# A change to a kernel

A Trainium2 kernel in Tile. Each change is traced through the code before it is run; then its result is given, and at the end why.

## The inputs

From the reference program:

~~~python
D_MODEL = 1024
BATCH = 1
SEQ = 256
DEPTH = 1
DEC_BATCH = 1
DEC_SEQ = 1024
PAST_LEN = 512
GRID_W = 64
HEAD_DIM_A = 64
WIDTH_A = D_MODEL
N_HEADS_A = WIDTH_A // (2 * HEAD_DIM_A)
HEAD_DIM_B = 64
WIDTH_B = D_MODEL
N_HEADS_B = WIDTH_B // HEAD_DIM_B
LORA_R = 64
D_MIX = WIDTH_A + WIDTH_B
D_SHIFT = 3 * WIDTH_B + 4 * LORA_R
D_IN = 4 * WIDTH_A + D_SHIFT + WIDTH_B
Q_BLOCK = 128
ROPE_BASE = 10000.0
NORM_EPS = 1e-6
SUBLN_EPS = 1e-5
LNX_EPS = 64e-5
kernel_name = 'hymba_diffattn_rwkv7_prefix_dit'
F32 = jnp.float32
_first_inputs = setup_inputs
_narrow_inputs = setup_inputs
~~~

The reference program's inputs, by name, type and shape:

~~~text
x_prompt: float32 [1, 256, 1024]
x_sample: float32 [1, 1024, 1024]
cache_k: float32 [1, 1, 512, 8, 2, 64]
cache_v: float32 [1, 1, 512, 8, 128]
state_rwkv: float32 [1, 1, 2, 16, 64, 64]
c: float32 [1, 1024]
c_ctx: float32 [1024]
norm_g: float32 [1, 1024]
w_ada: float32 [1, 1024, 3072]
b_ada: float32 [1, 3072]
w_in: float32 [1, 1024, 8448]
lam_q1: float32 [1, 64]
lam_k1: float32 [1, 64]
lam_q2: float32 [1, 64]
lam_k2: float32 [1, 64]
subln_g: float32 [1, 128]
shift_mu: float32 [1, 2, 3328]
decay_w0: float32 [1, 2, 1024]
decay_w2: float32 [1, 2, 64, 1024]
iclr_a0: float32 [1, 2, 1024]
iclr_a2: float32 [1, 2, 64, 1024]
k_k: float32 [1, 1024]
k_a: float32 [1, 1024]
r_k: float32 [1, 16, 64]
lnx_g: float32 [1, 1024]
lnx_b: float32 [1, 1024]
w_out: float32 [1, 2048, 1024]
final_g: float32 [1024]
~~~

## The kernel

This version passes the check below. Parts that the changes do not touch are left out, as marked.

~~~python
import math
from contextlib import ExitStack
import numpy as np
import concourse.bass as bass
import concourse.tile as tile
from concourse import mybir
from concourse._compat import with_exitstack
F32 = mybir.dt.float32
F32R = mybir.dt.float32r
AF = mybir.ActivationFunctionType
ALU = mybir.AluOpType
AX = mybir.AxisListType
PSUM = bass.MemoryType.PSUM
DRAM = bass.MemoryType.DRAM
P = 128
D = 1024
KD = D // P
TL = 1024
TP = 256
T = TL + TP
NT = T // P
# ... lines 22 to 24 left out
H = 8
HD = 64
HB = 16
LR = 64
CH = 32
SEG = 256
NC = SEG // CH
COL_Q, COL_K, COL_V, COL_GA = 0, D, 2 * D, 3 * D
COL_R, COL_KB, COL_VB, COL_LORA, COL_GB = 4 * D, 5 * D, 6 * D, 7 * D, 7 * D + 4 * LR
CHUNKS = ((0, 512), (512, 512), (1024, 256))
UP = T + 3
DECAY = math.exp(-0.5)
# ... lines 37 to 42 stand in the diff
    return t + 1 if t < TL else t + 2
@with_exitstack
def tile_kernel(ctx: ExitStack, tc: tile.TileContext, i: dict, o: dict, heads=H, phases=3):
    nc = tc.nc
    dram = ctx.enter_context(tc.tile_pool(name="dram", bufs=1, space=DRAM))
    kp = ctx.enter_context(tc.tile_pool(name="kp", bufs=1))
    s = {}
    def scratch(name, shape):
        s[name] = dram.tile(shape, F32, tag=name, name=name)
    scratch("qhi", [D, T])
    scratch("qlo", [D, T])
    scratch("khi", [D, NK])
# ... lines 55 to 62 stand in the diff
    scratch("n2", [HB, T])
    scratch("oT", [2 * D, T])
# ... lines 65 to 70 stand in the diff
    neglam = kp.tile([P, 1], F32, name="neglam")
    subg = kp.tile([P, 1], F32, name="subg")
    lnh = kp.tile([P, 2, 8], F32, name="lnh")
    with ExitStack() as p1:
        hp = p1.enter_context(tc.tile_pool(name="hp", bufs=1))
# ... lines 76 to 91 left out
        gs = hp.tile([P, KD, 2], F32, name="gs")
# ... lines 93 to 98 left out
        wp = p1.enter_context(tc.tile_pool(name="wp", bufs=2))
        psg = p1.enter_context(tc.tile_pool(name="psg", bufs=3, space=PSUM))
        with ExitStack() as p0:
            sp = p0.enter_context(tc.tile_pool(name="sp", bufs=1))
            xp = p0.enter_context(tc.tile_pool(name="xp", bufs=2))
            pst = p0.enter_context(tc.tile_pool(name="pst", bufs=2, space=PSUM))
# ... lines 105 to 174 left out
            ss = sp.tile([P, NT], F32, name="ss")
# ... lines 176 to 190 left out
                    pt = pst.tile([P, 512], F32, tag="pt", name=f"pt{g0}_{k}")
# ... lines 192 to 201 left out
        for dst, src, m, a in ((ka2[:, 0, :], "k_a", 0.5, 0.0), (ka2[:, 1, :], "k_a", -0.5, 1.0),
                               (lnh[:, 0, :], "lnx_g", 0.5, 0.0), (lnh[:, 1, :], "lnx_b", 0.5, 0.0)):
# ... lines 204 to 207 left out
        wcs = ap.tile([P, 8, 5, 2, NC], F32, name="wcs")
# ... lines 209 to 220 left out
            whi = wp.tile([P, KD, P], F32R, tag="whi", name=f"whi_{nm}")
            wlo = wp.tile([P, KD, P], F32R, tag="wlo", name=f"wlo_{nm}")
# ... lines 223 to 292 left out
            td = ap.tile([P, T], F32, tag="td", name=f"td{p}{d}")
# ... lines 294 to 324 left out
        def products(p, d, r, k, kn, wx, td, ta):
            st = -1 if d else 1
            for c0 in range(0, T // CH, NC):
                sg = c0 // NC
                it = 0 if sg == 4 else (4 - sg if d else 1 + sg)
                tk = slice(c0 * CH, (c0 + NC) * CH)
                v3 = lambda x: x[:, tk].rearrange("p (c t) -> p c t", t=CH)
                ra = ap.tile([P, NC, HD], F32, tag="ra", name=f"ra{p}{d}{c0}", bufs=2)
                bk = ap.tile([P, NC, HD], F32, tag="bk", name=f"bk{p}{d}{c0}", bufs=1)
                rv, av = ra[:, ::st, 0:CH], ra[:, ::st, CH:HD][:, :, ::st]
                kv, bv = bk[:, ::st, 0:CH], bk[:, ::st, CH:HD][:, :, ::st]
                wv_ = wx[:, c0:c0 + NC]
# ... lines 337 to 343 stand in the diff
                nc.gpsimd.tensor_tensor(ta[:, tk], ta[:, tk], k[:, tk], op=ALU.mult)
                nc.gpsimd.tensor_tensor(kv, v3(ta), v3(td), op=ALU.mult)
                km = ap.tile([P, NC, P], F32, tag="km", name=f"km{p}{d}{c0}", bufs=1)
# ... lines 347 to 352 left out
                pt = psm.tile([P, NC // 2, P], F32, tag="psm", name=f"ptk{p}{d}{c0}")
                for c in range(0, NC, 2):
                    nc.tensor.transpose(pt[:, c // 2, :], bk[:, c:c + 2], ident)
                for e in range(2):
# ... lines 357 to 363 stand in the diff
            yield padded(u)
            k = shift(u, COL_KB + p * P, f"k{p}")
# ... lines 366 to 394 left out
            kn = ap.tile([P, T], F32, tag="kn", name=f"kn{p}")
# ... lines 396 to 484 left out
        for n, (c0, gen, nm) in enumerate(plan):
# ... lines 486 to 493 left out
        nw = heads * 10
        for h in range(2):
            nc.sync.dma_start(s["wc"][:, 0:nw, h, :], wcs[64 * h:64 * h + 64, 0:heads].rearrange("r p i d c -> r (p i d) c"))
# ... lines 497 to 535 stand in the diff
        return SEG * (sg if d == 0 else 3 - sg)
    def rsq(x, scale, eps, nm):
        n = x.shape[1]
        r = wk.tile([P, 8], F32, tag="rsq", name=f"rsq{nm}", bufs=2)[:, 0:n]
        e = nc.gpsimd
        if scale != 1.0 or eps != 0.0:
            e.tensor_scalar(x, x, scale, eps, op0=ALU.mult, op1=ALU.add)
        e.tensor_tensor(r, x, nhalf[:, 0:n], op=ALU.pow)
        e.tensor_tensor(x, x, r, op=ALU.mult)
# ... lines 545 to 562 stand in the diff
        n = 32 * len(grp)
# ... lines 564 to 571 stand in the diff
        e = nc.gpsimd
        e.memset(tt[:n], 0.0)
        e.memset(tt.rearrange("p s t -> p (s t)")[:n, 0:CH * CH:CH + 1], 1.0)
        for t in range(CH - 1):
            j, w = t + 1, CH - 1 - t
            mv = tmp[:n, 0:j * w].rearrange("p (j w) -> p j w", w=w)
# ... lines 578 to 690 stand in the diff
                                    ident[0:64, 0:64])
            nc.scalar.copy(fo, px[0:64, 0:256].rearrange("p (d k) -> p d k", d=2))
# ... lines 693 to 737 stand in the diff
    def load_q(h, g):
        n0, n = QG[g]
        c = slice(n0, n0 + n)
# ... lines 741 to 746 left out
    def load_k(h, g):
# ... lines 748 to 753 left out
        src = s["khi"][h * P:(h + 1) * P, c].rearrange("(m r) k -> r m k", m=2)
# ... lines 755 to 758 left out
    def load_v(h, g):
        k0, n = KC[g]
        z = "s" if g == 3 else ""
        vk = ap.tile([P, n // P, P], F32, tag="vk" + z, name=f"vk_{h}_{g}", bufs=1 if g == 3 else 4)
# ... lines 763 to 795 stand in the diff
            q = qs[h, qb // 4][m].bitcast(F32R)
            rows = slice(64 * m, 64 * m + 64)
            qc = slice(qb % 4 * P, qb % 4 * P + P)
            kn = B["kn"]
            nk = len(B["ch"])
            ka, kl, _ = ks[h, B["ch"][c]]
# ... lines 802 to 806 left out
            nc.vector.tensor_scalar(pm[:, c * 512:c * 512 + kn], sc, -0.125, mn[:, c - 1:c] if c else None, op0=ALU.mult,
                                    op1=ALU.min, accum_out=mn[:, c:c + 1])
            if c < nk - 1:
# ... lines 810 to 820 stand in the diff
            nk = len(B["ch"])
            l = B["l"]
            b = qb % 4
            ns = 1 if nk == 1 else ES
# ... lines 825 to 830 left out
        def combine(n, c):
            B = st[n]
            v = slice(512 * c, 512 * c + B["kn"])
            a = B["p"][0][:, v]
            nc.vector.scalar_tensor_tensor(a, B["p"][1][:, v], B["cc"], a, op0=ALU.mult, op1=ALU.add)
        def trans(n, c):
# ... lines 837 to 859 stand in the diff
            nt = B["kn"] // P
            last = len(B["ch"]) - 1
            for t in range(nt):
                nc.tensor.matmul(po, B["aT"][c][:, t * P:(t + 1) * P], vk[:, t, :],
                                 start=(c == 0 and t == 0), stop=(c == last and t == nt - 1))
# ... lines 865 to 888 stand in the diff
            nc.gpsimd.tensor_tensor(f, f, sg, op=ALU.add)
# ... lines 890 to 905 stand in the diff
        for g in range(4):
# ... lines 907 to 911 left out
        for n in range(NB + 2):
# ... lines 913 to 916 left out
            if new:
                h, qb = blocks[n]
                nk = 1 if qb >= 8 else 3
                if qb % 4 == 0:
                    ob = ap.tile([P, 4, P], F32, tag="ob", name=f"ob{h}_{qb}", bufs=2)
                    l = ap.tile([P, 2, 4], F32, tag="l", name=f"l{h}_{qb}", bufs=2)
                    ss = ap.tile([P, 4], F32, tag="oss", name=f"oss{h}_{qb}", bufs=2)
                st[n] = {"ch": (3,) if qb >= 8 else (0, 1, 2), "kn": 256 if qb >= 8 else 512, "p": (pbuf[n % 2], pbuf[2]), "aT": [],
# ... lines 925 to 933 stand in the diff
                        load_v(h + 1, 0)
                    if qb == 5:
                        load_q(h + 1, 0)
# ... lines 937 to 959 stand in the diff
                yield cost
            for c in range(nk, kp_ - 1):
                combine(p, c + 1)
            if new and h + 1 < heads:
# ... lines 964 to 967 left out
                if qb == 9:
# ... lines 969 to 1056 stand in the diff
    nc.vector.tensor_scalar(x, x, scale, eps, op0=ALU.mult, op1=ALU.add)
    nc.scalar.activation(r, x, AF.Sqrt)
    nc.vector.reciprocal(r, r)
    nc.vector.tensor_tensor(x, x, r, op=ALU.mult)
# ... lines 1061 to 1112 stand in the diff
OUT = (("y_prompt", (1, TP, D)), ("y_sample", (1, TL, D)), ("new_k", (1, 1, TP, H, 2, HD)),
       ("new_v", (1, 1, TP, H, 2 * HD)), ("new_s", (1, 1, 2, HB, HD, HD)))
def constants():
    f = np.float32
    inv = (f(10000.0) ** (-np.arange(16, dtype=f) / f(16))).astype(f)
# ... lines 1118 to 1122 left out
        pos = (tok // HD if d < 32 else tok % HD).astype(f)
# ... lines 1124 to 1160 left out
~~~

## The check

Each version is built for the chip and then run in the instruction-level simulator with its race detector on. The run must end, and the outputs must be finite and agree with the reference within bounds. A version can fail by a data race, a semaphore race, a deadlock, NaN or inf, wrong values, a read of memory that it has not written, or a refusal by the build. The simulator fills memory that was never written with NaN and refuses most reads of bytes that still belong to an earlier tile. Tile gives a tile its slot at its first write; tiles of one tag take their slots in the order in which the code first writes them, while other ready work may be reordered; a deadlock over slots is found when the kernel is built.

## Change 1, to the kernel above

~~~diff
--- before.py
+++ after.py
@@ -37,6 +37,11 @@
 LAM_INIT = 0.2
 RATE = 1.0
 ES = 2
+TBUF = 3
+YBUF = 1
+NDEL = 6
+ODEL = 8
+PDEL = 14
 PV_A = (("norm_g", 8), ("b_ada", 24), ("shift_mu", 52), ("decay_w0", 16), ("iclr_a0", 16), ("k_k", 8))
 PV_B = (("k_a", 8), ("r_k", 8), ("lnx_g", 8), ("lnx_b", 8), ("subln_g", 1))
 def upos(t):
@@ -55,8 +60,8 @@
     scratch("klo", [D, NK])
     scratch("va", [H, T, P])
     scratch("ga", [D, T])
-    scratch("ra", [H, 5, HD, 2, 2, NC * HD])
-    scratch("kt", [H, 5, HD, 2, 2, NC * P])
+    scratch("ra", [H, 5, 2, HD, 2, 2, NC // 2 * HD])
+    scratch("kt", [H, 5, 2, HD, 2, 2, NC // 2 * P])
     scratch("vb", [T, D])
     scratch("bv", [D, T])
     scratch("gb", [D, T])
@@ -65,6 +70,7 @@
     scratch("wc", [HD, 8 * 5 * 2, 2, NC])
     scratch("gate", [2, D])
     scratch("y", [2, T, D])
+    scratch("acc", [T, D])
     gate_d = s["gate"]
     ident = kp.tile([P, P], F32, name="ident")
     nc.sync.dma_start(ident, i["ident"])
@@ -337,7 +343,8 @@
                 nc.vector.tensor_tensor(rv, v3(r), wv_[:, :, 1 - d:1 - d + CH], op=ALU.mult)
                 nc.vector.scalar_tensor_tensor(av, v3(k), pc("k_k", p), wv_[:, :, d:d + CH], op0=ALU.mult, op1=ALU.mult)
                 for h in range(2):
-                    nc.sync.dma_start(s["ra"][p, it, :, h, d], ra[64 * h:64 * h + 64].rearrange("r c x -> r (c x)"))
+                    nc.sync.dma_start(s["ra"][p, it, :, :, h, d].rearrange("f r y -> r f y"),
+                                      ra[64 * h:64 * h + 64].rearrange("r (f c) x -> r f (c x)", f=2))
                 nc.vector.scalar_tensor_tensor(bv, v3(ta), 1.0, v3(kn), op0=ALU.add, op1=ALU.mult)
                 nc.vector.scalar_tensor_tensor(bv, bv, -0.5, v3(td), op0=ALU.mult, op1=ALU.mult)
                 nc.gpsimd.tensor_scalar(ta[:, tk], ta[:, tk], ka2[:, 0, p:p + 1], ka2[:, 1, p:p + 1], op0=ALU.mult, op1=ALU.add)
@@ -357,7 +364,8 @@
                     for h in range(2):
                         nc.scalar.copy(km[64 * h:64 * h + 64, e:NC:2, 0:HD], pt[64 * e:64 * e + 64, :, 64 * h:64 * h + 64])
                 for h in range(2):
-                    nc.sync.dma_start(s["kt"][p, it, :, h, d], km[64 * h:64 * h + 64].rearrange("r c x -> r (c x)"))
+                    nc.sync.dma_start(s["kt"][p, it, :, :, h, d].rearrange("f r y -> r f y"),
+                                      km[64 * h:64 * h + 64].rearrange("r (f c) x -> r f (c x)", f=2))
         def b_k(p):
             rows = slice(p * P, (p + 1) * P)
             u = ut(f"u_k{p}")
@@ -497,39 +505,36 @@
     if phases >= 2:
         with ExitStack() as p2:
             mix_phase(p2, tc, i, o, s, ident, dram, neglam, subg, lnh, heads)
-    if phases >= 3:
-        with ExitStack() as p3:
-            out_phase(p3, tc, i, o, s)
 def mix_phase(ctx, tc, i, o, s, ident, dram, neglam, subg, lnh, heads):
     nc = tc.nc
-    cp = ctx.enter_context(tc.tile_pool(name="cp", bufs=1))
-    wk = ctx.enter_context(tc.tile_pool(name="wk", bufs=1))
-    ap = ctx.enter_context(tc.tile_pool(name="at", bufs=1))
-    pss = ctx.enter_context(tc.tile_pool(name="pss", bufs=3, space=PSUM))
+    op = ctx.enter_context(tc.tile_pool(name="op", bufs=1))
     psx = ctx.enter_context(tc.tile_pool(name="psx", bufs=1, space=PSUM))
     pst = ctx.enter_context(tc.tile_pool(name="pst2", bufs=2, space=PSUM))
-    ctx.enter_context(tc.manual_schedule())
+    cw = ctx.enter_context(ExitStack())
+    cp = cw.enter_context(tc.tile_pool(name="cp", bufs=1))
+    wk = cw.enter_context(tc.tile_pool(name="wk", bufs=1))
+    aw_ = cw.enter_context(ExitStack())
+    ap = aw_.enter_context(tc.tile_pool(name="at", bufs=1))
+    pss = aw_.enter_context(tc.tile_pool(name="pss", bufs=2, space=PSUM))
     lanes = [x for x in range(2) if x < heads]
     items = {x: [(p, g) for p in range(x, heads, 2) for g in range(-1, 4)] for x in lanes}
     n_item = len(items[0])
+    n_half = 2 * n_item
+    HN = NC // 2
     bank = [psx.tile([P, 512], F32, name=f"bank{x}") for x in range(2)]
-    ysb = {(x, n): cp.tile([P, NC, HD], F32, name=f"ys{x}{n}") for x in lanes for n in range(2)}
-    wcs = cp.tile([HD, 8, 5, 2, 2, NC], F32, name="wcs")
-    nc.sync.dma_start(wcs[:, 0:heads].rearrange("r p i d h c -> r (p i d h c)"),
-                      s["wc"][:, 0:10 * heads].rearrange("r x h c -> r (x h c)"))
+    yb = psx.tile([P, 512], F32, name="yb")
     nhalf = cp.tile([P, 8], F32, name="nhalf")
     nc.gpsimd.memset(nhalf, -0.5)
     slots = {}
-    Tbs = [cp.tile([P, 2, NC, CH], F32, name=f"Tb{n}") for n in range(2)]
     for x in lanes:
         for n in range(2):
-            L = cp.tile([P, 2, 2, NC, P], F32, name=f"L{x}{n}")
-            R = cp.tile([P, 2, NC, P], F32, name=f"R{x}{n}")
+            L = cp.tile([P, 2, 2, HN, P], F32, name=f"L{x}{n}")
+            R = cp.tile([P, HN, 2, P], F32, name=f"R{x}{n}")
             for h in range(2):
                 for d in range(2):
                     nc.vector.tensor_copy(L[0:64, h, d, :, 0:64],
-                                          ident[0:64, 0:64].unsqueeze(1).broadcast_to([HD, NC, HD]))
-            slots[x, n] = (L, R, Tbs[n])
+                                          ident[0:64, 0:64].unsqueeze(1).broadcast_to([HD, HN, HD]))
+            slots[x, n] = (L, R)
     def tok0(sg, d):
         if sg < 0:
             return TL
@@ -545,18 +550,19 @@
         e.tensor_tensor(x, x, r, op=ALU.mult)
         e.tensor_scalar(x, x, -0.5, 1.5, op0=ALU.mult, op1=ALU.add)
         e.tensor_tensor(x, x, r, op=ALU.mult)
-    def load_item(m):
+    def load_half(j):
+        m, f = j // 2, j % 2
         for x in lanes:
             p, sg = items[x][m]
-            L, R, Tb = slots[x, m % 2]
+            L, R = slots[x, j % 2]
             nc.sync.dma_start(L[64:128].rearrange("r h d c y -> r (h d c y)"),
-                              s["kt"][p, sg + 1].rearrange("r h d y -> r (h d y)"))
+                              s["kt"][p, sg + 1, f].rearrange("r h d y -> r (h d y)"))
             nc.sync.dma_start(L[0:64, :, :, :, 64:128].rearrange("r h d c y -> r (h d c) y"),
-                              s["ra"][p, sg + 1].rearrange("r h d (c y) -> r (h d c) y", y=HD))
+                              s["ra"][p, sg + 1, f].rearrange("r h d (c y) -> r (h d c) y", y=HD))
             for d in range(2):
-                t0 = tok0(sg, d)
-                src = s["vb"][t0:t0 + SEG, p * P:(p + 1) * P].rearrange("(c t) v -> t c v", t=CH)
-                nc.sync.dma_start(R[64:96, d], src[:, ::-1] if d else src)
+                t0 = tok0(sg, d) + P * (1 - f if d else f)
+                src = s["vb"][t0:t0 + P, p * P:(p + 1) * P].rearrange("(c t) v -> t c v", t=CH)
+                nc.sync.dma_start(R[64:96, :, d, :], src[:, ::-1] if d else src)
     tds = {}
     def inverse(b):
         grp = [(x, m) for x in lanes for m in (2 * b, 2 * b + 1) if m < n_item]
@@ -564,8 +570,9 @@
         aw = wk.tile([P, CH, CH], F32, tag="aw", name=f"aw{b}")
         for g, (x, m) in enumerate(grp):
             p, sg = items[x][m]
-            kt = s["kt"][p, sg + 1, CH:HD].rearrange("t h d (c y) -> (h d c) t y", y=P)
-            nc.sync.dma_start(aw[32 * g:32 * g + 32], kt[:, :, 96:128])
+            for f in range(2):
+                kt = s["kt"][p, sg + 1, f, CH:HD].rearrange("t h d (c y) -> (h d c) t y", y=P)
+                nc.sync.dma_start(aw[32 * g + 16 * f:32 * g + 16 * f + 16], kt[:, :, 96:128])
         yield
         tt = wk.tile([P, CH, CH], F32, tag="tt", name=f"tt{b}")
         tmp = wk.tile([P, CH * CH // 4], F32, tag="tmp", name=f"tmp{b}")
@@ -578,113 +585,128 @@
             e.tensor_tensor(mv, aw[:n, t:t + 1, t + 1:CH].broadcast_to([n, j, w]),
                             tt[:n, 0:j, t:t + 1].broadcast_to([n, j, w]), op=ALU.mult)
             e.tensor_tensor(tt[:n, 0:j, t + 1:CH], tt[:n, 0:j, t + 1:CH], mv, op=ALU.add)
-            if t % 2:
-                yield
-        td = dram.tile([P, CH, CH], F32, tag=f"td{b % 2}", name=f"td{b}")
+            yield
+        td = dram.tile([CH, P, CH], F32, tag=f"td{b % 2}", name=f"td{b}")
         tds[b] = (td, {(x, m): g for g, (x, m) in enumerate(grp)})
-        yield
-        nc.sync.dma_start(td[:n].rearrange("p s t -> p (s t)"), tt[:n].rearrange("p s t -> p (s t)"))
-    def load_inv(m):
+        nc.gpsimd.dma_start(td[:, 0:n].rearrange("s u t -> u s t"), tt[:n])
+    Tbs = {}
+    def load_inv(j):
+        m, f = j // 2, j % 2
         td, grp = tds[m // 2]
         for x in lanes:
-            g = grp[x, m]
-            Tb = slots[x, m % 2][2]
-            for h in range(2):
-                r, q = 32 * g + 16 * h, 64 * x + 32 * h
-                nc.sync.dma_start(Tb[q:q + 32].rearrange("s d c t -> s (d c) t"), td[r:r + 16].rearrange("c s t -> s c t"))
-    sts, fins = {}, {}
-    def load_state(x, p):
-        st = wk.tile([HD, 2, P], F32, tag="st", name=f"st{p}", bufs=2)
-        for d in range(2):
-            nc.sync.dma_start(st[:, d, :].rearrange("v (h k) -> v h k", h=2),
-                              i["state_rwkv"][0, 0, d, 2 * p:2 * p + 2].rearrange("h v k -> v h k"))
-        sts[p] = st
+            u = 32 * grp[x, m] + 16 * f
+            Tb = cp.tile([P, 16, CH], F32, tag="Tb", name=f"Tb{x}_{j}", bufs=TBUF)
+            for q in range(3):
+                nc.sync.dma_start(Tb[32 * q:32 * q + 32].rearrange("s u t -> s (u t)"),
+                                  td[:, u:u + 16].rearrange("s u t -> s (u t)"))
+            Tbs[x, j] = Tb
+    def prep(j, x):
+        L = slots[x, j % 2][0]
+        Tb = Tbs.pop((x, j))
+        Lv = L[0:96].rearrange("p h d c y -> p (h d c) y")[:, :, 96:128]
+        At = cp.tile([P, 16, CH], F32, tag="At", name=f"At{x}_{j}", bufs=2)
+        nc.vector.transpose(At[0:96], Lv)
+        pp = pst.tile([P, 512], F32, tag="pt", name=f"pp{x}_{j}")
+        for u in range(16):
+            for q in range(3):
+                r = slice(32 * q, 32 * q + 32)
+                nc.tensor.matmul(pp[r, 32 * u:32 * u + 32], At[r, u, :], Tb[r, u, :], start=True, stop=True,
+                                 tile_position=(32 * q, 32 * q))
+        nc.scalar.copy(Lv, pp[0:96].rearrange("p (u t) -> p u t", t=CH))
+    sts, fins, wcs = {}, {}, {}
+    def load_pairs(m):
+        p0 = items[0][m][0]
+        n = len(lanes)
+        w = wk.tile([HD, 2, 5, 2, 2, NC], F32, tag="wc", name=f"wc{p0}", bufs=2)
+        nc.sync.dma_start(w[:, 0:n].rearrange("r p i d h c -> r (p i d h c)"),
+                          s["wc"][:, 10 * p0:10 * (p0 + n)].rearrange("r x h c -> r (x h c)"))
+        for x in lanes:
+            p = p0 + x
+            wcs[p] = w[:, x]
+            st = wk.tile([HD, 2, P], F32, tag="st", name=f"st{p}", bufs=2)
+            for d in range(2):
+                nc.sync.dma_start(st[:, d, :].rearrange("v (h k) -> v h k", h=2),
+                                  i["state_rwkv"][0, 0, d, 2 * p:2 * p + 2].rearrange("h v k -> v h k"))
+            sts[p] = st
     def start_item(x, m):
         p, sg = items[x][m]
-        R = slots[x, m % 2][1]
+        R = slots[x, 0][1]
         if sg == -1:
-            nc.gpsimd.memset(R[0:64, :, 0, :], 0.0)
-            load_state(x, p)
+            nc.gpsimd.memset(R[0:64, 0], 0.0)
         if sg == 0:
-            ensure("pt", 2)
-            px = pst.tile([P, 512], F32, tag="pt", name=f"pst{p}")
-            recycle("pt", 2, None)
+            px = bank[x]
             for g in range(4):
                 nc.tensor.transpose(px[0:64, 64 * g:64 * g + 64], sts[p][:, g // 2, 64 * (g % 2):64 * (g % 2) + 64],
                                     ident[0:64, 0:64])
-            nc.scalar.copy(R[0:64, :, 0, :], px[0:64, 0:256].rearrange("p (d v) -> p d v", d=2))
-    def step(m, k, fill):
-        zs = {}
+            nc.scalar.copy(R[0:64, 0], px[0:64, 0:256].rearrange("p (d v) -> p d v", d=2))
+    ysb = {}
+    def step(j, k, fill):
+        m, f = j // 2, j % 2
+        c = HN * f + k
         for x in lanes:
-            L, R, Tb = slots[x, m % 2]
+            L, R = slots[x, j % 2]
             for d in range(2):
                 for h in range(2):
-                    q = 64 * x + 32 * h
-                    nc.tensor.matmul(bank[x][q:q + 32, 256 + 64 * d:320 + 64 * d], L[0:96, h, d, k, 96:128],
-                                     R[0:96, d, k, 64 * h:64 * h + 64], start=True, stop=True, tile_position=(0, q))
-            zs[x] = wk.tile([P, P], F32, tag=f"zs{x}", name=f"zs{x}_{m}_{k}", bufs=2)
-            nc.scalar.copy(zs[x][64 * x:64 * x + 64], bank[x][64 * x:64 * x + 64, 256:384])
+                    u = 64 + 32 * h
+                    nc.tensor.matmul(bank[x][u:u + 32, 64 * d:64 * d + 64], L[0:96, h, d, k, 96:128],
+                                     R[0:96, k, d, 64 * h:64 * h + 64], start=True, stop=True, tile_position=(0, u))
+            for h in range(2):
+                u = 64 + 32 * h
+                nc.scalar.copy(R[96:128, k, :, 64 * h:64 * h + 64],
+                               bank[x][u:u + 32, 0:128].rearrange("p (d v) -> p d v", d=2))
         fill(0)
         for x in lanes:
-            L, R, Tb = slots[x, m % 2]
-            for d in range(2):
-                for h in range(2):
-                    q, u = 64 * x + 32 * h, 64 + 32 * h
-                    nc.tensor.matmul(bank[x][u:u + 32, 64 * d:64 * d + 64], Tb[q:q + 32, d, k, :],
-                                     zs[x][q:q + 32, 64 * d:64 * d + 64], start=True, stop=True, tile_position=(q, u))
-            for h in range(2):
-                u = 64 + 32 * h
-                nc.scalar.copy(R[96:128, :, k, 64 * h:64 * h + 64],
-                               bank[x][u:u + 32, 0:128].rearrange("p (d v) -> p d v", d=2))
-        fill(1)
-        for x in lanes:
             p, sg = items[x][m]
-            L, R, Tb = slots[x, m % 2]
+            L, R = slots[x, j % 2]
             for h in range(2):
                 for d in range(2):
-                    c = 64 * (2 * d + h)
-                    nc.tensor.matmul(bank[x][0:64, c:c + 64], L[:, h, d, k, 0:64], R[:, d, k, 64 * h:64 * h + 64],
+                    o_ = 64 * (2 * d + h)
+                    nc.tensor.matmul(bank[x][0:64, o_:o_ + 64], L[:, h, d, k, 0:64], R[:, k, d, 64 * h:64 * h + 64],
                                      start=True, stop=True)
             dst = None
-            if k < NC - 1:
-                dst = R[0:64, :, k + 1, :]
+            if k < HN - 1:
+                dst = R[0:64, k + 1]
+            elif f == 0:
+                dst = slots[x, (j + 1) % 2][1][0:64, 0]
             elif sg == -1:
                 fins[p] = wk.tile([HD, 2, P], F32, tag="fin", name=f"fin{p}", bufs=2)
                 dst = fins[p]
             elif sg < 3:
-                dst = slots[x, (m + 1) % 2][1][0:64, :, 0, :]
+                dst = slots[x, (j + 1) % 2][1][0:64, 0]
             if dst is not None:
-                w = wcs[:, p, sg + 1, :, :, k:k + 1].broadcast_to([HD, 2, 2, HD])
+                w = wcs[p][:, sg + 1, :, :, c:c + 1].broadcast_to([HD, 2, 2, HD])
                 nc.vector.tensor_tensor(dst.rearrange("p d (h v) -> p d h v", h=2),
                                         bank[x][0:64, 0:256].rearrange("p (d h v) -> p d h v", d=2, h=2), w, op=ALU.mult)
+        fill(1)
         for x in lanes:
-            L, R, Tb = slots[x, m % 2]
-            c = 384 + 64 * (k % 2)
+            L, R = slots[x, j % 2]
+            if c == 0:
+                ysb[x, m] = cp.tile([P, NC, HD], F32, tag=f"ys{x}", name=f"ys{x}_{m}", bufs=YBUF)
+            o_ = 128 * x + 64 * (c % 2)
             for h in range(2):
                 for d in range(2):
                     q = 64 * h + 32 * d
-                    nc.tensor.matmul(bank[x][q:q + 32, c:c + 64], L[:, h, d, k, 64:96], R[:, d, k, 64 * h:64 * h + 64],
+                    nc.tensor.matmul(yb[q:q + 32, o_:o_ + 64], L[:, h, d, k, 64:96], R[:, k, d, 64 * h:64 * h + 64],
                                      start=True, stop=True, tile_position=(0, q))
-            if k % 2:
-                nc.scalar.copy(ysb[x, m % 2][:, k - 1:k + 1, :], bank[x][:, 384:512].rearrange("p (c v) -> p c v", v=HD))
-        fill(2)
+        if c % 2:
+            for x in lanes:
+                nc.scalar.copy(ysb[x, m][:, c - 1:c + 1, :], yb[:, 128 * x:128 * x + 128].rearrange("p (c v) -> p c v", v=HD))
     def store_y(m):
         for x in lanes:
             p, sg = items[x][m]
+            y = ysb.pop((x, m))
             for h in range(2):
                 for d in range(2):
                     q = 64 * h + 32 * d
                     t0 = tok0(sg, d)
                     dst = s["y"][d, t0:t0 + SEG, p * P + 64 * h:p * P + 64 * h + 64].rearrange("(c t) v -> t c v", t=CH)
-                    nc.sync.dma_start(dst[:, ::-1] if d else dst, ysb[x, m % 2][q:q + 32])
+                    nc.sync.dma_start(dst[:, ::-1] if d else dst, y[q:q + 32])
     def finals(m):
         for x in lanes:
             p, sg = items[x][m]
             if sg != -1:
                 continue
-            ensure("pt", 2)
-            px = pst.tile([P, 512], F32, tag="pt", name=f"pfin{p}")
-            recycle("pt", 2, None)
+            px = bank[x]
             fo = wk.tile([HD, 2, P], F32, tag="st", name=f"fo{p}", bufs=2)
             for g in range(4):
                 nc.tensor.transpose(px[0:64, 64 * g:64 * g + 64], fins[p][:, g // 2, 64 * (g % 2):64 * (g % 2) + 64],
@@ -693,45 +715,53 @@
             for d in range(2):
                 nc.sync.dma_start(o["new_s"][0, 0, d, 2 * p:2 * p + 2].rearrange("h v k -> v h k"),
                                   fo[:, d, :].rearrange("v (h k) -> v h k", h=2))
-    def norm(p):
-        rows = slice(p * P, (p + 1) * P)
-        NG, nt = 4, 256
-        v3 = lambda a: a.rearrange("p t (h v) -> p (t h) v", h=2)
+    done = set()
+    def norm(p, g0):
+        nl = len(lanes)
+        rows = slice(p * P, (p + nl) * P)
+        nt = 256
+        NG = 2 * nl * 2
+        v3 = lambda a: a.rearrange("p t (g v) -> p (t g) v", v=HD)
         bc = lambda a: a.unsqueeze(2).broadcast_to([P, NG, HD])
-        for g0 in (8, 0, 2, 4, 6):
-            nm = f"{p}_{g0}"
-            cols = slice(g0 * P, g0 * P + nt)
-            y = [wk.tile([P, 2, P], F32, tag=f"y{d}", name=f"y{d}{nm}", bufs=1) for d in range(2)]
-            for d in range(2):
-                nc.sync.dma_start(y[d], s["y"][d, cols, rows].rearrange("(t p) v -> p t v", p=P))
-            gb = wk.tile([P, nt], F32, tag="gb", name=f"gb{nm}", bufs=1)
-            bv = wk.tile([P, nt], F32, tag="bv", name=f"bv{nm}", bufs=1)
-            nc.sync.dma_start(gb, s["gb"][rows, cols])
-            nc.sync.dma_start(bv, s["bv"][rows, cols])
-            yield
-            m = wk.tile([P, NG], F32, tag="m", name=f"m{nm}", bufs=2)
-            r = wk.tile([P, NG], F32, tag="r", name=f"r{nm}", bufs=2)
-            nc.gpsimd.tensor_tensor(y[0], y[0], y[1], op=ALU.add)
-            yield
-            nc.vector.tensor_reduce(m, v3(y[0]), op=ALU.add, axis=AX.X)
-            nc.vector.tensor_scalar(m, m, 1.0 / HD, None, op0=ALU.mult)
-            nc.gpsimd.tensor_tensor(v3(y[0]), v3(y[0]), bc(m), op=ALU.subtract)
-            yield
-            nc.scalar.activation(y[1], y[0], AF.Square)
-            yield
-            nc.vector.tensor_reduce(r, v3(y[1]), op=ALU.add, axis=AX.X)
-            rsq(r, 1.0 / HD, 64e-5, f"ln{nm}")
-            nc.gpsimd.tensor_tensor(v3(y[0]), v3(y[0]), bc(r), op=ALU.mult)
-            yield
-            ensure("pt", 2)
-            px = pst.tile([P, 512], F32, tag="pt", name=f"pyt{nm}")
-            recycle("pt", 2, None)
+        nm = f"{p}_{g0}"
+        cols = slice(g0 * P, g0 * P + nt)
+        y = [wk.tile([P, 2, nl * P], F32, tag=f"y{d}", name=f"y{d}{nm}", bufs=1) for d in range(2)]
+        for d in range(2):
+            nc.sync.dma_start(y[d], s["y"][d, cols, rows].rearrange("(t p) v -> p t v", p=P))
+        gb = wk.tile([P, nl, nt], F32, tag="gb", name=f"gb{nm}", bufs=1)
+        bv = wk.tile([P, nl, nt], F32, tag="bv", name=f"bv{nm}", bufs=1)
+        nc.sync.dma_start(gb, s["gb"][rows, cols].rearrange("(x p) t -> p x t", p=P))
+        nc.sync.dma_start(bv, s["bv"][rows, cols].rearrange("(x p) t -> p x t", p=P))
+        yield
+        yield
+        m = wk.tile([P, NG], F32, tag="m", name=f"m{nm}", bufs=2)
+        r = wk.tile([P, NG], F32, tag="r", name=f"r{nm}", bufs=2)
+        nc.gpsimd.tensor_tensor(y[0], y[0], y[1], op=ALU.add)
+        yield
+        yield
+        nc.vector.tensor_reduce(m, v3(y[0]), op=ALU.add, axis=AX.X)
+        nc.vector.tensor_scalar(m, m, 1.0 / HD, None, op0=ALU.mult)
+        nc.gpsimd.tensor_tensor(v3(y[0]), v3(y[0]), bc(m), op=ALU.subtract)
+        yield
+        yield
+        nc.scalar.activation(y[1], y[0], AF.Square)
+        yield
+        nc.vector.tensor_reduce(r, v3(y[1]), op=ALU.add, axis=AX.X)
+        rsq(r, 1.0 / HD, 64e-5, f"ln{nm}")
+        nc.gpsimd.tensor_tensor(v3(y[0]), v3(y[0]), bc(r), op=ALU.mult)
+        for _ in range(NDEL):
+            yield
+        px = yb[:, 256:512]
+        for x in range(nl):
             for t in range(2):
-                nc.tensor.transpose(px[:, t * P:(t + 1) * P], y[0][:, t, :], ident)
-            nc.vector.scalar_tensor_tensor(bv, px[:, 0:nt], lnh[:, 0, p:p + 1], bv, op0=ALU.mult, op1=ALU.add)
-            nc.vector.scalar_tensor_tensor(bv, bv, lnh[:, 1, p:p + 1], gb, op0=ALU.add, op1=ALU.mult)
-            yield
-            nc.sync.dma_start(s["oT"][D + p * P:D + (p + 1) * P, cols], bv)
+                nc.tensor.transpose(px[:, t * P:(t + 1) * P], y[0][:, t, x * P:(x + 1) * P], ident)
+            bx, q = bv[:, x, :], p + x
+            nc.vector.scalar_tensor_tensor(bx, px, lnh[:, 0, q:q + 1], bx, op0=ALU.mult, op1=ALU.add)
+            nc.vector.scalar_tensor_tensor(bx, bx, lnh[:, 1, q:q + 1], gb[:, x, :], op0=ALU.add, op1=ALU.mult)
+            yield
+        nc.sync.dma_start(s["oT"][D + p * P:D + (p + nl) * P, cols].rearrange("(x p) t -> p x t", p=P), bv)
+        for t in range(2):
+            done.add(("b", p // 2, g0 + t))
     QG = ((0, 512), (512, 512), (1024, 256))
     KC = ((0, 512), (512, 512), (1024, 512), (1536, 256))
     qs, ks = {}, {}
@@ -763,33 +793,9 @@
         src = i["cache_v"][0, 0, :, h] if g == 0 else s["va"][h, k0 - PAST:k0 - PAST + n]
         nc.sync.dma_start(vk, src.rearrange("(t p) d -> p t d", p=P))
         ks[h, g][2] = vk
-    queue = []
-    def later_act(f):
-        h = [f]
-        queue.append(h)
-        return h
-    def drain(k=None, upto=None):
-        while queue:
-            if upto is not None and not any(q is upto for q in queue):
-                return
-            if upto is None and k is not None:
-                if k == 0:
-                    return
-                k -= 1
-            queue.pop(0)[0]()
-    ring = {}
-    def recycle(tag, n, h):
-        r = ring.setdefault(tag, [])
-        r.append(h)
-        if len(r) > n:
-            r.pop(0)
-    def ensure(tag, n):
-        r = ring.get(tag, [])
-        if len(r) >= n and r[0] is not None:
-            drain(upto=r[0])
     def attention():
         blocks = [(h, qb) for h in range(heads) for qb in range(NT)]
-        st, grp = {}, {}
+        st = {}
         def scores(n, m, c):
             h, qb = blocks[n]
             B = st[n]
@@ -810,11 +816,9 @@
                 return
             w = kn * nk
             ns = 1 if nk == 1 else ES
-            def ex(k):
+            for k in range(ns):
                 v = pm[:, w // ns * k:w // ns * (k + 1)]
                 nc.scalar.activation(v, v, AF.Exp, bias=mn[:, c:c + 1], scale=-1.0, accum_out=B["l3"][:, m, k:k + 1])
-            for k in range(ns):
-                B["ex"] = later_act(lambda k=k: ex(k))
         def weight(n):
             h, qb = blocks[n]
             B = st[n]
@@ -837,23 +841,16 @@
             h, qb = blocks[n]
             B = st[n]
             kn = B["kn"]
-            ensure("pt", 2)
             pt = pst.tile([P, 512], F32, tag="pt", name=f"pa{h}_{qb}_{c}")
             for t in range(kn // P):
                 nc.tensor.transpose(pt[:, t * P:(t + 1) * P], B["p"][0][:, 512 * c + t * P:512 * c + (t + 1) * P], ident)
-            def cp_():
-                aT = ap.tile([P, 512], F32, tag="aT", name=f"aT{h}_{qb}_{c}", bufs=2)
-                nc.scalar.copy(aT[:, :kn], pt[:, :kn])
-                B["aT"].append(aT)
-            B["hT"] = later_act(cp_)
-            recycle("pt", 2, B["hT"])
+            aT = ap.tile([P, 512], F32, tag="aT", name=f"aT{h}_{qb}_{c}", bufs=2)
+            nc.scalar.copy(aT[:, :kn], pt[:, :kn])
+            B["aT"].append(aT)
         def values(n, c):
             h, qb = blocks[n]
             B = st[n]
-            while len(B["aT"]) <= c:
-                drain(1)
             if c == 0:
-                ensure("po", 1)
                 B["po"] = psx.tile([P, P], F32, tag="po", name=f"po{h}_{qb}")
             po = B["po"]
             vk = ks[h, B["ch"][c]][2]
@@ -865,24 +862,22 @@
             if c < last:
                 return
             b = qb % 4
-            def evac():
-                nc.scalar.activation(B["ob"][:, b, :], po, AF.Square, accum_out=B["ss"][:, b:b + 1])
-                nc.scalar.copy(B["ob"][:, b, :], po)
-                if qb in (3, 7, 9):
-                    outs.append(output(n))
-                del st[n]
-            recycle("po", 1, later_act(evac))
+            nc.scalar.activation(B["ob"][:, b, :], po, AF.Square, accum_out=B["ss"][:, b:b + 1])
+            nc.scalar.copy(B["ob"][:, b, :], po)
+            if qb in (3, 7, 9):
+                outs.append(output(n, B, qb % 4 + 1))
             if h + 1 < heads:
                 for g in {7: (1, 2), 9: (3,)}.get(qb, ()):
                     load_v(h + 1, g)
-        def output(n):
+            del st[n]
+        def output(n, B, gn):
             h, qb = blocks[n]
-            B = grp[n]
-            gn = B["gn"]
+            g0 = qb // 4 * 4
+            c = slice(g0 * P, (qb + 1) * P)
             nm = f"{h}_{qb}"
             f = ap.tile([P, 4], F32, tag="f", name=f"f{nm}")[:, 0:gn]
             ga = ap.tile([P, 512], F32, tag="ga", name=f"ga{nm}")[:, :gn * P]
-            nc.sync.dma_start(ga, s["ga"][h * P:(h + 1) * P, B["c"]])
+            nc.sync.dma_start(ga, s["ga"][h * P:(h + 1) * P, c])
             lg, sg = B["l"][:, 0, 0:gn], B["ss"][:, 0:gn]
             nc.gpsimd.tensor_tensor(f, lg, lg, op=ALU.mult)
             nc.gpsimd.tensor_scalar(f, f, 1e-5 * P, None, op0=ALU.mult)
@@ -890,16 +885,18 @@
             rsq(f, 1.0 / P, 0.0, f"o{nm}")
             ov = B["ob"][:, 0:gn, :]
             nc.gpsimd.tensor_tensor(ov, ov, f.unsqueeze(2).broadcast_to([P, gn, P]), op=ALU.mult)
-            for _ in range(4):
+            for _ in range(ODEL):
                 yield
-            ensure("pt", 2)
-            pt = pst.tile([P, 512], F32, tag="pt", name=f"pot{nm}")
-            for t in range(gn):
-                nc.tensor.transpose(pt[:, t * P:(t + 1) * P], B["ob"][:, t, :], ident)
-            nc.vector.scalar_tensor_tensor(ga, pt[:, :gn * P], subg, ga, op0=ALU.mult, op1=ALU.mult)
-            recycle("pt", 2, None)
-            yield
-            nc.sync.dma_start(s["oT"][h * P:(h + 1) * P, B["c"]], ga)
+            px = yb[:, 256:512]
+            for t0 in range(0, gn, 2):
+                for t in range(2):
+                    nc.tensor.transpose(px[:, t * P:(t + 1) * P], B["ob"][:, t0 + t, :], ident)
+                gv = ga[:, t0 * P:(t0 + 2) * P]
+                nc.vector.scalar_tensor_tensor(gv, px, subg, gv, op0=ALU.mult, op1=ALU.mult)
+                yield
+            nc.sync.dma_start(s["oT"][h * P:(h + 1) * P, c], ga)
+            for t in range(g0, qb + 1):
+                done.add(("a", h, t))
         pbuf = [ap.tile([P, NKL], F32, name=f"pb{k}") for k in range(3)]
         for g in range(3):
             load_q(0, g)
@@ -925,9 +922,6 @@
                          "ob": ob, "l": l, "ss": ss}
                 for k, sh_ in (("mn", [P, 2, 3]), ("l3", [P, 2, ES]), ("cc", [P, 1])):
                     st[n][k] = ap.tile(sh_, F32, tag=k, name=f"{k}{h}_{qb}", bufs=3)
-                if qb in (3, 7, 9):
-                    g0 = qb // 4 * 4
-                    grp[n] = {"ob": ob, "l": l, "ss": ss, "gn": qb + 1 - g0, "c": slice(g0 * P, (qb + 1) * P)}
                 if h + 1 < heads:
                     if qb == 2:
                         load_k(h + 1, 0)
@@ -937,23 +931,18 @@
             kp_ = len(st[p]["ch"]) if p is not None else 0
             cost = 0.45 if nk == 3 else 0.25
             for c in range(nk):
-                drain(1)
                 scores(n, 0, c)
                 yield cost
             if p is not None:
-                drain(upto=st[p]["ex"])
                 weight(p)
                 combine(p, 0)
             if pp is not None:
-                drain(1)
                 values(pp, len(st[pp]["ch"]) - 1)
                 yield 0.87
             if p is not None:
-                drain(1)
                 trans(p, 0)
                 yield 0.43
             for c in range(nk):
-                drain(1)
                 if c < kp_ - 1:
                     combine(p, c + 1)
                 scores(n, 1, c)
@@ -969,88 +958,162 @@
                     load_k(h + 1, 3)
                     load_q(h + 1, 2)
             for c in range(kp_ - 1):
-                drain(1)
                 trans(p, c + 1)
                 yield 0.43
-                drain(1)
                 values(p, c)
                 yield 0.87
-        while queue:
-            drain(1)
-            yield 0.3
+    TORD = (8, 9, 2, 3, 4, 5, 0, 1, 6, 7)
+    n_set = (heads + 1) // 2
+    def project(j, fp=None):
+        sl = [h * P for h in (2 * j, 2 * j + 1) if h < heads]
+        na = len(sl)
+        sl += [D + r for r in sl]
+        KS = len(sl)
+        whi = op.tile([P, 4, D], F32R, tag="whi", name=f"wohi{j}")
+        wlo = op.tile([P, 4, D], F32R, tag="wlo", name=f"wolo{j}")
+        for k, r in enumerate(sl):
+            for n in range(2):
+                c = slice(n * 512, n * 512 + 512)
+                w = op.tile([P, 512], F32, tag="wst", name=f"wst{j}_{k}_{n}", bufs=2)
+                nc.sync.dma_start(w, i["w_out"][0, r:r + P, c])
+                yield
+                nc.scalar.copy(whi[:, k, c], w)
+                nc.gpsimd.tensor_tensor(wlo[:, k, c], w, whi[:, k, c], op=ALU.subtract)
+        last = j == n_set - 1
+        if last:
+            fp = fp()
+            gb = fp.tile([P, 2, D], F32, name="gateb")
+            fg = fp.tile([P, D], F32, name="fgb")
+            for m in range(2):
+                nc.scalar.dma_start(gb[:, m, :], s["gate"][m].unsqueeze(0).broadcast_to([P, D]))
+            nc.scalar.dma_start(fg, i["final_g"].unsqueeze(0).broadcast_to([P, D]))
+        for t in TORD:
+            cols = slice(t * P, t * P + P)
+            while not ({("b", j, t)} | {("a", r // P, t) for r in sl[:na]} <= done):
+                yield
+            of = op.tile([P, 4, P], F32, tag="of", name=f"of{j}_{t}")
+            ohi = op.tile([P, 4, P], F32R, tag="ohi", name=f"ohi{j}_{t}")
+            olo = op.tile([P, 4, P], F32R, tag="olo", name=f"olo{j}_{t}")
+            for b in range(2):
+                r = D * b + sl[0]
+                nc.sync.dma_start(of[:, na * b:na * b + na], s["oT"][r:r + na * P, cols].rearrange("(k p) t -> p k t", p=P))
+            acc = op.tile([P, D], F32, tag="acc", name=f"acc{j}_{t}")
+            if j > 0:
+                nc.sync.dma_start(acc, s["acc"][cols])
+            yield
+            nc.scalar.copy(ohi[:, 0:KS], of[:, 0:KS])
+            nc.gpsimd.tensor_tensor(olo[:, 0:KS], of[:, 0:KS], ohi[:, 0:KS], op=ALU.subtract)
+            yield
+            if last:
+                x = fp.tile([P, D], F32, tag="x", name=f"x{t}", bufs=2)
+                src = i["x_sample"][0, cols, :] if t < 8 else i["x_prompt"][0, (t - 8) * P:(t - 7) * P, :]
+                nc.sync.dma_start(x, src)
+            for n in range(2):
+                c = slice(n * 512, n * 512 + 512)
+                ps = pst.tile([P, 512], F32, tag="pt", name=f"pso{j}_{t}_{n}")
+                for k in range(KS):
+                    nc.tensor.matmul(ps, ohi[:, k, :], whi[:, k, c], start=(k == 0), stop=False)
+                    nc.tensor.matmul(ps, ohi[:, k, :], wlo[:, k, c], start=False, stop=False)
+                    nc.tensor.matmul(ps, olo[:, k, :], whi[:, k, c], start=False, stop=(k == KS - 1))
+                if j == 0:
+                    nc.scalar.copy(acc[:, c], ps)
+                else:
+                    nc.vector.tensor_tensor(acc[:, c], ps, acc[:, c], op=ALU.add)
+                yield
+            if not last:
+                nc.sync.dma_start(s["acc"][cols], acc)
+                continue
+            m = 1 if t < 8 else 0
+            nc.gpsimd.tensor_tensor(acc, acc, gb[:, m, :], op=ALU.mult)
+            nc.vector.tensor_tensor(x, x, acc, op=ALU.add)
+            ss = fp.tile([P, 1], F32, tag="ss", name=f"fss{t}", bufs=2)
+            y = fp.tile([P, D], F32, tag="y", name=f"fy{t}", bufs=2)
+            nc.scalar.activation(y, x, AF.Square, accum_out=ss)
+            rsqrt(nc, fp, ss, 1.0 / D, 1e-6, f"f{t}")
+            nc.vector.scalar_tensor_tensor(y, x, ss, fg, op0=ALU.mult, op1=ALU.mult)
+            dst = o["y_sample"][0, cols, :] if t < 8 else o["y_prompt"][0, (t - 8) * P:(t - 7) * P, :]
+            nc.scalar.dma_start(dst, y)
     att = attention()
-    outs = []
-    norms = []
+    outs, norms, projs = [], [], []
     later = {}
     state = {"credit": 0.0, "inv": None}
-    def attn():
-        r = next(att, None)
-        for g in outs[:1]:
-            if next(g, "end") == "end":
-                outs.pop(0)
-        return r
+    def turn(q):
+        if q and next(q[0], "end") == "end":
+            q.pop(0)
     inv = inverse(0)
     next(inv)
-    load_item(0)
-    attn()
-    if n_item > 1:
-        load_item(1)
-    for _ in range(32):
-        next(inv, None)
-        attn()
+    load_half(0)
+    load_pairs(0)
+    next(att)
+    load_half(1)
     for _ in inv:
-        pass
+        next(att)
     load_inv(0)
-    for _ in range(8):
-        attn()
-    if n_item > 1:
-        load_inv(1)
+    load_inv(1)
+    for x in lanes:
+        prep(0, x)
     n_tick = n_item * NC
-    total = heads * (8 * (6 * 0.45 + 3 * 1.3) + 2 * (4 * 0.25 + 1.3)) - 40 * 0.5
-    rate = total / (3 * n_tick) * RATE
+    total = heads * (8 * (6 * 0.45 + 3 * 1.3) + 2 * (4 * 0.25 + 1.3)) - 32 * 0.5
+    rate = total / (2 * n_tick) * RATE
     def at(t, f):
         later.setdefault(t, []).append(f)
     def fill(pos):
         state["credit"] += rate
         while state["credit"] > 0:
-            r = attn()
+            r = next(att, None)
             if r is None:
                 break
+            turn(outs)
             state["credit"] -= r
         if state["inv"] is not None:
-            next(state["inv"], None)
-        if norms and pos != 1:
-            if next(norms[0], "end") == "end":
-                norms.pop(0)
+            for _ in range(1 + pos):
+                next(state["inv"], None)
+        turn(norms)
+        if pos:
+            turn(projs)
     for m in range(n_item):
-        for k in range(NC):
-            t = m * NC + k
+        sg = items[0][m][1]
+        for c in range(NC):
+            t = m * NC + c
+            j, k = 2 * m + c // HN, c % HN
             for f in later.pop(t, []):
                 f()
-            if k == 0:
+            if c == 0:
                 for x in lanes:
                     start_item(x, m)
-                if 1 <= m and m + 1 < n_item:
-                    load_item(m + 1)
                 if m % 2 == 0 and m + 2 < n_item:
                     state["inv"] = inverse(m // 2 + 1)
-                    at(t + 2 * NC - 2, lambda m=m: load_inv(m + 2))
-                    if m + 3 < n_item:
-                        at(t + 2 * NC + 1, lambda m=m: load_inv(m + 3))
-            step(m, k, fill)
+                if sg == 2 and m + 2 < n_item:
+                    load_pairs(m + 2)
+            if k == 0 and 1 <= j and j + 1 < n_half:
+                at(t + 1, lambda j=j: load_half(j + 1))
+                if j + 1 >= 2:
+                    at(t + 1, lambda j=j: load_inv(j + 1))
+            if k == 2 and j + 1 < n_half:
+                for x in lanes:
+                    prep(j + 1, x)
+            step(j, k, fill)
         at(t + 2, lambda m=m: store_y(m))
         at(t + 2, lambda m=m: finals(m))
-        if m % 5 == 4:
-            for x in lanes:
-                at(t + 4, lambda q=items[x][m][0]: norms.append(norm(q)))
+        for sg_, gs in ((-1, (8,)), (2, (2, 4)), (3, (0, 6))):
+            if sg == sg_:
+                for g0 in gs:
+                    at(t + 5, lambda q=items[0][m][0], g0=g0: norms.append(norm(q, g0)))
+        if sg == 3 and m + 1 < n_item:
+            at(t + PDEL, lambda j=m // 5: projs.append(project(j)))
     for t in sorted(later):
         for f in later[t]:
             f()
-    while attn() is not None:
+    while next(att, None) is not None:
+        turn(outs)
+    while outs or norms or projs:
+        turn(outs)
+        turn(norms)
+        turn(projs)
+    aw_.close()
+    cw.close()
+    for _ in project(n_set - 1, lambda: ctx.enter_context(tc.tile_pool(name="fp", bufs=1))):
         pass
-    for g in outs + norms:
-        for _ in g:
-            pass
 def rsqrt(nc, pool, x, scale, eps, nm):
     shape = list(x.shape)
     r = pool.tile(shape, F32, tag="rsq_r", name=f"rsq_r{nm}")
@@ -1061,52 +1124,6 @@
     nc.vector.tensor_tensor(x, x, r, op=ALU.mult)
     nc.vector.tensor_scalar(x, x, -0.5, 1.5, op0=ALU.mult, op1=ALU.add)
     nc.vector.tensor_tensor(x, x, r, op=ALU.mult)
-def out_phase(ctx, tc, i, o, s):
-    nc = tc.nc
-    wq = ctx.enter_context(tc.tile_pool(name="wq", bufs=1))
-    oq = ctx.enter_context(tc.tile_pool(name="oq", bufs=2))
-    pso = ctx.enter_context(tc.tile_pool(name="pso2", bufs=8, space=PSUM))
-    KO = 2 * KD
-    whi = wq.tile([P, KO, D], F32R, name="wohi")
-    wlo = wq.tile([P, KO, D], F32R, name="wolo")
-    gb = wq.tile([P, 2, D], F32, name="gateb")
-    fg = wq.tile([P, D], F32, name="fgb")
-    for m in range(2):
-        nc.scalar.dma_start(gb[:, m, :], s["gate"][m].unsqueeze(0).broadcast_to([P, D]))
-    nc.scalar.dma_start(fg, i["final_g"].unsqueeze(0).broadcast_to([P, D]))
-    for k in range(KO):
-        w = oq.tile([P, D], F32, tag="wo", name=f"wo{k}", bufs=1)
-        nc.sync.dma_start(w, i["w_out"][0, k * P:(k + 1) * P, :])
-        nc.scalar.copy(whi[:, k, :], w)
-        nc.gpsimd.tensor_tensor(wlo[:, k, :], w, whi[:, k, :], op=ALU.subtract)
-    for t in range(NT):
-        of = oq.tile([P, KO, P], F32, tag="of", name=f"of{t}")
-        olo = oq.tile([P, KO, P], F32R, tag="olo", name=f"olo{t}", bufs=1)
-        nc.sync.dma_start(of, s["oT"][:, t * P:(t + 1) * P].rearrange("(k p) t -> p k t", p=P))
-        ohi = oq.tile([P, KO, P], F32R, tag="ohi", name=f"ohi{t}")
-        nc.scalar.copy(ohi, of)
-        nc.vector.tensor_tensor(olo, of, ohi, op=ALU.subtract)
-        x = oq.tile([P, D], F32, tag="x", name=f"x{t}")
-        src = i["x_sample"][0, t * P:(t + 1) * P, :] if t < 8 else i["x_prompt"][0, (t - 8) * P:(t - 7) * P, :]
-        nc.sync.dma_start(x, src)
-        m = 1 if t < 8 else 0
-        for n in range(2):
-            c = slice(n * 512, n * 512 + 512)
-            ps = pso.tile([P, 512], F32, tag="ps", name=f"pso{t}_{n}")
-            for k in range(KO):
-                nc.tensor.matmul(ps, ohi[:, k, :], whi[:, k, c], start=(k == 0), stop=False)
-                nc.tensor.matmul(ps, ohi[:, k, :], wlo[:, k, c], start=False, stop=False)
-                nc.tensor.matmul(ps, olo[:, k, :], whi[:, k, c], start=False, stop=(k == KO - 1))
-            g = oq.tile([P, 512], F32, tag="g", name=f"g{t}_{n}", bufs=1)
-            nc.vector.tensor_tensor(g, ps, gb[:, m, c], op=ALU.mult)
-            nc.gpsimd.tensor_tensor(x[:, c], x[:, c], g, op=ALU.add)
-        ss = oq.tile([P, 1], F32, tag="ss", name=f"fss{t}")
-        y = oq.tile([P, D], F32, tag="y", name=f"fy{t}")
-        nc.scalar.activation(y, x, AF.Square, accum_out=ss)
-        rsqrt(nc, oq, ss, 1.0 / D, 1e-6, f"f{t}")
-        nc.vector.scalar_tensor_tensor(y, x, ss, fg, op0=ALU.mult, op1=ALU.mult)
-        dst = o["y_sample"][0, t * P:(t + 1) * P, :] if t < 8 else o["y_prompt"][0, (t - 8) * P:(t - 7) * P, :]
-        nc.scalar.dma_start(dst, y)
 IN = ("x_prompt", "x_sample", "cache_k", "cache_v", "state_rwkv", "c", "c_ctx", "norm_g", "w_ada", "b_ada",
       "w_in", "lam_q1", "lam_k1", "lam_q2", "lam_k2", "subln_g", "shift_mu", "decay_w0", "decay_w2",
       "iclr_a0", "iclr_a2", "k_k", "k_a", "r_k", "lnx_g", "lnx_b", "w_out", "final_g")
~~~

### Trace

1. Hunks in order.
 - Constants TBUF=3, YBUF=1, NDEL, ODEL, PDEL.
 - DRAM `ra`/`kt` gain a half axis f; new DRAM `acc`.
 - `products` stores by halves.
 - `mix_phase`: pools reordered, `op` added, pss 3 to 2, new PSUM `yb`, `manual_schedule` gone, L/R halved, `Tb` becomes a tag.
 - `load_half`, `inverse`, `load_inv`, new `prep` (folds Tb into L), `load_pairs`, `start_item`, `step`, `store_y`, `finals`.
 - `norm` covers both lanes and puts its transposes in `yb`.
 - `later_act`/`drain`/`ring` removed from attention.
 - `project` replaces `out_phase`; driver rewritten.

2. PSUM. Is there a ninth bank? psx holds bank0, bank1, `yb` and `po`: 4. pst holds 2 and pss 2. That is 8 with single-bank tiles, and the chip has 8.

3. SBUF, per partition.
 - Before, cp: ys 8192, wcs 5120, Tb 4096, L 65536, R 32768, nhalf 32 = 115744. wk: 19456 plus 128 of small tiles = 19584. Sum 135328.
 - After, op: 32768 + 4096 + 6144 + 4096 = 47104. cp: 4096 + 32 + 32768 + 16384 + 6144 + 4096 = 63520. wk: 24064 + 192 = 24256. Sum 134880.
 - `ap` keeps its printed tiles. The total shrinks by 448 bytes, apart from padding. `fp` opens only after `aw_.close()` and `cw.close()`.

4. Half layout. `s["ra"][p, it, :, :, h, d]` is [2,64,256], viewed as r f y; the source `r (f c) x -> r f (c x)` is [64,2,256]. `kt` gives [64,2,512] on both sides. On load, `s["kt"][p, sg+1, f]` is [64,2,2,512], matching `L[64:128]`, [64,2,2,4,128]. Is direction 1 split the wrong way? `ra[:, ::st]` stores in scan order, so f=0 is the later tokens; `P * (1 - f if d else f)` picks offset 128 for d=1, f=0, and `src[:, ::-1]` reverses its four chunks. Consistent.

5. Inverse units. `(h d c)` with strides 1024, 512, 128 merges into 16 units at stride 128, written to `aw[32*g+16*f]`. `td` is now [s, unit, t], and `load_inv` reads units `32*g+16*f` for 16. L's own flattening is (h d c) with c=4: the same u. Four groups give n=128, so no row of `td` stays unwritten.

6. Algebra of `prep`. The old code formed zs = L^T R, then Tb^T zs. `At` holds each 32x32 block transposed, so the matmul gives B·Tb, and `(B·Tb)^T R = Tb^T B^T R`. The same value, with K=96 summed over rows 0:96, for which Tb has three copies. The Trainium skill's Vector page says the DVE transposes in independent 32x32 blocks; 96 partitions by 16 blocks of 32 fits. `Lv` has a unit stride of 128, and nothing printed contradicts that view. This is a residual build risk.

7. Row tiles in `pp`. Tiles (0,0), (32,32), (64,64) write one bank. Could they collide? The PSUM page of the Trainium skill measures the row-tile error within one bank × quadrant, and says that pairs of two different engines on different quadrants run clean; here q writes only partitions 32q..32q+31. It also quotes a vendor line forbidding different row tiles in one bank, so some doubt stays. Every matmul has start=True into its own columns, and nothing accumulates across them, so cleared bits lose no data.

8. Tb slots. `load_inv(0)` and `load_inv(1)` first-write four tiles against three slots. Does x1_1 deadlock? It waits for a release, the first being Tb x0_0 after `prep(0, 0)`. That prep needs L and Tb from DMAs issued earlier, and a `pt` slot whose holders are evacuated at once by `nc.scalar.copy(aT...)`. Nothing in it needs a later sync DMA, so there is no cycle. Later, `load_inv(j+1)` runs at k=1 of j, after `prep(j)`: no more than two are live.

9. Inverse timing. The generator takes 33 nexts. Started at tick 8m, it gets 1+2 per tick (`range(1 + pos)`), finishing in 11 ticks. The first `load_inv(2m+4)` is at tick 8(m+1)+4+1 = 8m+13, so `tds` exists. In the prologue `for _ in inv` drains it.

10. `step`. j=0, k=0: `start_item` clears `R[0:64, 0]`; z goes to partitions 64:128, columns 0:128; S to 0:64, columns 0:256. At k=3, f=0, dst is the other slot's R row 0. At f=1 with sg=-1 it is `fins`, and `start_item` for sg=0 writes slot 0. For sg=3 there is no dst, and the next item memsets. Every R[0:64,k] read was written. `load_half(j+1)` at k=1 overwrites a slot last read by j-1, an order Tile tracks.

11. `ys` with one slot. `ysb[x, m]` is created at c=0, but first written by the copy at c=1. `store_y(m-1)` sits at tick 8m-1+2 = 8m+1, popped before that step. The read precedes the new first write: no cycle.

12. `st`, `wc`. st tiles are consumed at m=1, c=0; `fo` takes the slots at tick 9; `load_pairs` follows at m=3 for m=5. The third `wc` load, at m=8, needs the first, last read at m=4. Closed.

13. `yb` sharing. y uses columns 0:256; `norm` and `output` use 256:512. Each transposes and reads before a yield, so their uses are ordered in the trace. Tile serializes two engines' accesses to the same bank within a tensor, which covers DVE reading beside PE and ACT.

14. Norm readiness. After sg=2, d=0 has segments 0,1,2 and d=1 has 3,2,1: groups 2 and 4 are complete. After sg=3, 0 and 6. They are appended at t+5, after the stores at t+2. NG=8 fits `rsq`'s [P,8].

15. Attention without the queue. `trans` appends aT immediately, so `B["aT"][c]` exists. aT with two slots: values(p,0) precedes trans(p,2), and values(pp,last) precedes trans(p,0). `output` gets B before `del st[n]`; it needs 11 turns, and at head change about 14 pass before the next group's `l` write. `pbuf[2]`: combine(p,c) precedes scores(n,1,c).

16. `project`. k order is (2j, 2j+1, D+2j, D+2j+1) and `of` fills 0:2 and 2:4 alike. acc: j=0 writes, j=1,2 reload and store, j=3 reloads and finishes. `done` gates each read of oT; `("b", p//2, ...)` and `("a", h, t)` match the keys tested. For j=3 all outs and norms are drained first, so its `yield` loop ends.

17. Weighing. No certain fault appeared. The riskiest new access is `prep`'s in-place rewrite of L, closed by the k=1 load and k=2 prep ordering and by matching u orders. What remains is the build's acceptance of the strided DVE transpose, and scheduling without `manual_schedule`. The forecast is a pass.

Verdict before the run: it passes the check (chance of passing: 73 in 100).

### Result

The version passed the check.

## Why change 1 passed

A near version produced NaN or inf:

~~~text
NonfiniteError: oT_72 has 16384 nan elements, 50%
~~~

From that version to this one:

~~~diff
--- before.py
+++ after.py
@@ -716,18 +716,21 @@
                 nc.sync.dma_start(o["new_s"][0, 0, d, 2 * p:2 * p + 2].rearrange("h v k -> v h k"),
                                   fo[:, d, :].rearrange("v (h k) -> v h k", h=2))
+    done = set()
     def norm(p, g0):
-        rows = slice(p * P, (p + 1) * P)
-        NG, nt = 4, 256
-        v3 = lambda a: a.rearrange("p t (h v) -> p (t h) v", h=2)
+        nl = len(lanes)
+        rows = slice(p * P, (p + nl) * P)
+        nt = 256
+        NG = 2 * nl * 2
+        v3 = lambda a: a.rearrange("p t (g v) -> p (t g) v", v=HD)
         bc = lambda a: a.unsqueeze(2).broadcast_to([P, NG, HD])
         nm = f"{p}_{g0}"
         cols = slice(g0 * P, g0 * P + nt)
-        y = [wk.tile([P, 2, P], F32, tag=f"y{d}", name=f"y{d}{nm}", bufs=1) for d in range(2)]
+        y = [wk.tile([P, 2, nl * P], F32, tag=f"y{d}", name=f"y{d}{nm}", bufs=1) for d in range(2)]
         for d in range(2):
             nc.sync.dma_start(y[d], s["y"][d, cols, rows].rearrange("(t p) v -> p t v", p=P))
-        gb = wk.tile([P, nt], F32, tag="gb", name=f"gb{nm}", bufs=1)
-        bv = wk.tile([P, nt], F32, tag="bv", name=f"bv{nm}", bufs=1)
-        nc.sync.dma_start(gb, s["gb"][rows, cols])
-        nc.sync.dma_start(bv, s["bv"][rows, cols])
+        gb = wk.tile([P, nl, nt], F32, tag="gb", name=f"gb{nm}", bufs=1)
+        bv = wk.tile([P, nl, nt], F32, tag="bv", name=f"bv{nm}", bufs=1)
+        nc.sync.dma_start(gb, s["gb"][rows, cols].rearrange("(x p) t -> p x t", p=P))
+        nc.sync.dma_start(bv, s["bv"][rows, cols].rearrange("(x p) t -> p x t", p=P))
         yield
         yield
@@ -750,10 +753,14 @@
             yield
         px = yb[:, 256:512]
+        for x in range(nl):
+            for t in range(2):
+                nc.tensor.transpose(px[:, t * P:(t + 1) * P], y[0][:, t, x * P:(x + 1) * P], ident)
+            bx, q = bv[:, x, :], p + x
+            nc.vector.scalar_tensor_tensor(bx, px, lnh[:, 0, q:q + 1], bx, op0=ALU.mult, op1=ALU.add)
+            nc.vector.scalar_tensor_tensor(bx, bx, lnh[:, 1, q:q + 1], gb[:, x, :], op0=ALU.add, op1=ALU.mult)
+            yield
+        nc.sync.dma_start(s["oT"][D + p * P:D + (p + nl) * P, cols].rearrange("(x p) t -> p x t", p=P), bv)
         for t in range(2):
-            nc.tensor.transpose(px[:, t * P:(t + 1) * P], y[0][:, t, :], ident)
-        nc.vector.scalar_tensor_tensor(bv, px[:, 0:nt], lnh[:, 0, p:p + 1], bv, op0=ALU.mult, op1=ALU.add)
-        nc.vector.scalar_tensor_tensor(bv, bv, lnh[:, 1, p:p + 1], gb, op0=ALU.add, op1=ALU.mult)
-        yield
-        nc.sync.dma_start(s["oT"][D + p * P:D + (p + 1) * P, cols], bv)
+            done.add(("b", p // 2, g0 + t))
     QG = ((0, 512), (512, 512), (1024, 256))
     KC = ((0, 512), (512, 512), (1024, 512), (1536, 256))
@@ -889,4 +896,6 @@
                 yield
             nc.sync.dma_start(s["oT"][h * P:(h + 1) * P, c], ga)
+            for t in range(g0, qb + 1):
+                done.add(("a", h, t))
         pbuf = [ap.tile([P, NKL], F32, name=f"pb{k}") for k in range(3)]
         for g in range(3):
@@ -981,4 +990,6 @@
         for t in TORD:
             cols = slice(t * P, t * P + P)
+            while not ({("b", j, t)} | {("a", r // P, t) for r in sl[:na]} <= done):
+                yield
             of = op.tile([P, 4, P], F32, tag="of", name=f"of{j}_{t}")
             ohi = op.tile([P, 4, P], F32R, tag="ohi", name=f"ohi{j}_{t}")
@@ -1088,6 +1099,5 @@
             if sg == sg_:
                 for g0 in gs:
-                    for x in lanes:
-                        at(t + 5, lambda q=items[x][m][0], g0=g0: norms.append(norm(q, g0)))
+                    at(t + 5, lambda q=items[0][m][0], g0=g0: norms.append(norm(q, g0)))
         if sg == 3 and m + 1 < n_item:
             at(t + PDEL, lambda j=m // 5: projs.append(project(j)))
~~~

The riskiest place is `project` reading `s["oT"]` while later turns of `norm` and `output` still have to trace the DMAs that fill it. Tile takes a read-after-write only from a write traced earlier; a read traced first gets no wait for it, and the simulator fills unwritten memory with NaN. That rule comes from the code's trace order and the stated check.

`while not ({("b", j, t)} | {("a", r // P, t) for r in sl[:na]} <= done)` keeps it right. It holds `project` in `yield` until the keys exist, and both `done.add` lines stand after the `s["oT"]` stores, so the read is always traced behind its writes.

The near version lacks the set, both `done.add` lines and the wait; `PDEL` and `project`'s own unconditional `yield`s delayed its reads. Its message fits: each read takes `na * P` = 256 rows by 128 columns, 32768 elements, and 16384 is one block of 128 rows: likely one of a pair of heads or lanes stored and its partner not. The message does not name which. Merging both lanes into one `norm` makes the single key `("b", p // 2, g0 + t)` cover both row blocks.

The trace in hindsight. The forecast was right. Step 16 covers the place: "`done` gates each read of oT", with keys that match; the near version lacked that gate, and the merged `norm` too. Step 17 ranked `prep`'s rewrite of L as the riskiest access instead; the near run points to the oT read. Recounted and holding: 8 PSUM banks, 135328 against 134880 bytes, 33 nexts in 11 ticks, tick 8m+13, 11 turns against 14. Step 3 relied on partly printed `ap` tiles, and step 15 on `weight`, whose lines are partly left out. The result settles, for the build and simulator, step 6's strided transpose, step 7's three row tiles in one bank and the missing `manual_schedule`; on a chip these are not run.

To carry over. When a consumer generator is interleaved with producers through a DRAM scratch, check that every producer's store is traced before the consumer's read, for instance by a flag set after each store that gates the read, since a fixed delay in turns does not by itself ensure it.
